# A change to a kernel

A Trainium2 kernel in Tile. Each change is traced through the code before it is run; then its result is given, and at the end why.

## The inputs

From the reference program:

~~~python
D_MODEL = 2048
BATCH = 1
SEQ = 512
DEPTH = 1
SGU_WIDTH = D_MODEL // 2
SGU_CHUNK = 128
SGU_GROUPS = 8
SGU_GROUP_DIM = SGU_WIDTH // SGU_GROUPS
HY_WIDTH = D_MODEL // 2
HY_ORDER = 2
HY_SHORT = 3
HY_EMB = 33
HY_BANDS = (HY_EMB - 1) // 2
HY_FILTER_HIDDEN = 64
HY_DIRS = 2
HY_DECAY_TARGET = 1e-2
HY_FAST_DECAY = 0.3
HY_SLOW_DECAY = 1.5
HY_FILTER_INIT_SCALE = 0.05
N_BRANCHES = 2
D_FF = 4 * D_MODEL
IN_WIDTH = 2 * SGU_WIDTH + (HY_ORDER + 1) * HY_WIDTH + N_BRANCHES * D_MODEL
N_MOD = 6
DEEPNORM_ALPHA = (2.0 * DEPTH) ** 0.25
DEEPNORM_BETA = (8.0 * DEPTH) ** -0.25
LN_EPS = 1e-5
kernel_name = "hybrid_gmlp_hyena_deepnorm_adaln_block"
~~~

The reference program's inputs, by name, type and shape:

~~~text
x: float32 [1, 512, 2048]
c: float32 [1, 2048]
w_ada: float32 [1, 2048, 12288]
b_ada: float32 [1, 12288]
w_in: float32 [1, 2048, 9216]
b_in: float32 [1, 9216]
sgu_ln_g: float32 [1, 1024]
sgu_ln_b: float32 [1, 1024]
sgu_w: float32 [1, 8, 128, 128]
sgu_b: float32 [1, 8, 128]
hy_conv_w: float32 [1, 3, 3072]
hy_conv_b: float32 [1, 3072]
hy_w1: float32 [1, 33, 64]
hy_b1: float32 [1, 64]
hy_w2: float32 [1, 64, 64]
hy_b2: float32 [1, 64]
hy_freq: float32 [1, 64]
hy_w3: float32 [1, 64, 4096]
hy_skip: float32 [1, 2, 1024]
w_branch_a: float32 [1, 1024, 2048]
w_branch_b: float32 [1, 1024, 2048]
w_o: float32 [1, 2048, 2048]
b_o: float32 [1, 2048]
ln1_g: float32 [1, 2048]
ln1_b: float32 [1, 2048]
w_m1: float32 [1, 2048, 8192]
b_m1: float32 [1, 8192]
w_m2: float32 [1, 8192, 2048]
b_m2: float32 [1, 2048]
ln2_g: float32 [1, 2048]
ln2_b: float32 [1, 2048]
~~~

## The kernel

This version passes the check below.

~~~python
import math
from contextlib import ExitStack
import numpy as np
import concourse.bass as bass
import concourse.tile as tile
from concourse import mybir
from concourse._compat import with_exitstack
from concourse.masks import make_identity
F32 = mybir.dt.float32
F32R = mybir.dt.float32r
AF = mybir.ActivationFunctionType
OP = mybir.AluOpType
PSUM = bass.MemoryType.PSUM
DRAM = bass.MemoryType.DRAM
P = 128
D = 2048
L = 512
KC = D // P
W = 1024
FF = 8192
SLAB = 8
NSLAB = FF // (SLAB * P)
HID = 64
EMB = 33
LN_EPS = 1e-5
ALPHA = 2.0 ** 0.25
N2 = 2 * L
TWO_PI = 2.0 * math.pi
C1 = 6.28125
C2 = float(np.float32(np.round((TWO_PI - C1) * 2.0 ** 21) / 2.0 ** 21))
C3 = float(np.float32(TWO_PI - C1 - C2))
MAGIC = 1.5 * 2.0 ** 23
@with_exitstack
def block_kernel(ctx: ExitStack, tc: tile.TileContext, t):
    nc = tc.nc
    const = ctx.enter_context(tc.tile_pool(name="const", bufs=1))
    heap = ctx.enter_context(tc.tile_pool(name="heap", bufs=39))
    actp = ctx.enter_context(tc.tile_pool(name="actp", bufs=KC))
    wts = ctx.enter_context(tc.tile_pool(name="wts", bufs=3))
    small = ctx.enter_context(tc.tile_pool(name="small", bufs=2))
    dram = ctx.enter_context(tc.tile_pool(name="dram", bufs=1, space=DRAM))
    psum = ctx.enter_context(tc.tile_pool(name="psum", bufs=8, space=PSUM))
    ALL = slice(0, L)
    HALVES = slice(0, L // 2), slice(L // 2, L)
    def slot(name, dt=F32):
        return heap.tile([P, 512], dt, name=name, tag="slot")
    def slot_pair(name):
        return slot(name + "h", F32R), slot(name + "l", F32R)
    def act_pair(kc):
        both = actp.tile([P, 1024], F32R, name=f"act{kc}", tag="act")
        return both[:, 0:512], both[:, 512:1024]
    def bank(name):
        return psum.tile([P, 512], F32, name=name, tag="bank")
    def f32(ap):
        return ap.bitcast(F32)
    def load(dst, src):
        nc.sync.dma_start(dst, src)
        return dst
    def split(src, hi, lo):
        nc.scalar.copy(hi, src)
        nc.vector.tensor_tensor(lo, src, f32(hi), op=OP.subtract)
    def blocks():
        w_in, w_o, w1, w2 = t["w_in"], t["w_o"], t["w_m1"], t["w_m2"]
        for kp in range(8):
            for cg in (4, 5):
                yield w_in, cg, kp
        def groups():
            for cg in (6, 7, 8, 9, 14):
                yield w_in, cg
            for cg in range(4):
                if cg < 3:
                    yield w_in, 15 + cg
                yield t["w_b"], cg
            for cg in (2, 3, 10, 0, 1):
                yield w_in, cg
            for cg in range(4):
                yield t["w_a"], cg
                if cg < 3:
                    yield w_in, 11 + cg
            for cg in (0, 1, 2, 3, 3):
                yield w_o, cg
            for s in range(NSLAB):
                n = SLAB // 4
                if s == 0:
                    yield w1, 0
                for cg in range(n):
                    yield w1, s * n + cg
                for cg in (0, 1, 2, 3) if s < NSLAB - 1 else (0, 1, 2, 3, 3):
                    yield w2, s * 4 + cg
        for w, cg in groups():
            for kp in range(w.shape[1]):
                yield w, cg, kp
    class Weights:
        def __init__(self):
            self.blocks = blocks()
            self.raw, self.ready, self.ahead, self.done = [], [], 1, False
        def load(self):
            w, cg, kp = next(self.blocks, (None, 0, 0))
            if w is None:
                self.done = True
                return
            raw = wts.tile([P, 1024], F32, name="wraw", tag="wraw")
            load(raw, w[cg, kp])
            self.raw.append((raw, (w.name, cg, kp)))
        def take(self, w, cg, kp):
            while self.raw and len(self.ready) <= self.ahead:
                raw, what = self.raw.pop(0)
                hi = wts.tile([P, 1024], F32R, name="whi", tag="whi")
                lo = wts.tile([P, 1024], F32R, name="wlo", tag="wlo")
                split(raw, hi, lo)
                self.ready.append((hi, lo, what))
                self.load()
            hi, lo, what = self.ready.pop(0)
            assert what == (w.name, cg, kp), (what, w.name, cg, kp)
            return hi, lo
    weights = Weights()
    background = []
    def dense_steps(out, w, cg, pairs, act, tok=ALL, by_token=False, stages=None, tail=False):
        n = tok.stop - tok.start
        full = [bank(f"d{i}") for i in range(4)]
        out.extend(b[:, :n] for b in full)
        def products(i, kp, hi, lo):
            for j in range(2):
                kc = 2 * kp + j
                ah, al = act[kc]
                first, last = kc == 0, kc == 2 * pairs - 1
                if by_token:
                    s = slice(i * P, (i + 1) * P)
                    c = slice(512 * j, 512 * (j + 1))
                    terms = (ah[:, s], hi[:, c]), (ah[:, s], lo[:, c]), (al[:, s], hi[:, c])
                else:
                    s = slice(512 * j + i * P, 512 * j + (i + 1) * P)
                    terms = (hi[:, s], ah[:, tok]), (hi[:, s], al[:, tok]), (lo[:, s], ah[:, tok])
                for m, (a, b) in enumerate(terms):
                    nc.tensor.matmul(out[i], a, b, start=first and m == 0, stop=last and m == 2)
                if not tail or kp < pairs - 2:
                    yield
        kept = []
        for kp in range(pairs):
            hi, lo = weights.take(w, cg, kp)
            if tail and kp >= pairs - 2:
                kept.append((kp, hi, lo))
                if len(kept) == 2:
                    for i in range(4):
                        for k_ in kept:
                            for _ in products(i, *k_):
                                pass
                        for f in (stages or {}).get("tail", ()) if i == 1 else ():
                            f()
            else:
                live = [products(i, kp, hi, lo) for i in range(4)]
                for _ in range(2):
                    for g in live:
                        next(g)
            for f in (stages or {}).get(kp, ()):
                f()
            if background:
                background.pop(0)()
            yield
    def dense(*args, **kw):
        out = []
        for _ in dense_steps(out, *args, **kw):
            pass
        return out
    def rstd_of(var):
        ve, sd, y, q, r = (small.tile(list(var.shape), F32, name=f"rs{k}", tag=f"rs{k}") for k in range(5))
        nc.vector.tensor_scalar(ve, var, LN_EPS, None, op0=OP.add)
        nc.scalar.activation(sd, ve, AF.Sqrt)
        nc.vector.reciprocal(y, sd)
        nc.vector.tensor_mul(q, y, y)
        nc.vector.tensor_mul(q, q, ve)
        nc.vector.tensor_scalar(q, q, -0.5, 1.5, op0=OP.mult, op1=OP.add)
        nc.vector.tensor_mul(r, y, q)
        return r
    def cload(name, shape):
        return load(const.tile(list(shape), F32, name="c_" + name), t[name])
    hw1 = cload("hw1", (EMB, HID))
    featT = load(slot("featT")[:EMB], t["featT"])
    hcol = cload("hcol", (HID, 3))
    hw2 = cload("hw2", (HID, HID))
    bada = cload("bada", (P, 6, KC))
    cond = const.tile([P, D], F32, name="cond")
    for h in range(4):
        c_ = slice(512 * h, 512 * (h + 1))
        load(cond[:, c_], t["c"][:, c_].broadcast_to([P, 512]))
    ident = const.tile([P, P], F32, name="ident")
    make_identity(nc, ident)
    inv_d = const.tile([P, 1], F32, name="inv_d")
    nc.vector.memset(inv_d, 1.0 / D)
    mean4 = const.tile([P, P], F32, name="mean4")
    nc.vector.memset(mean4, 1.0 / 512.0)
    dots = const.tile([P, 6, KC, 2], F32, name="dots")
    mod = const.tile([P, 6, KC], F32, name="mod")
    class Modulation:
        def __init__(self, order, room=lambda: 0):
            self.order, self.raw, self.room = [(m, kc, h) for m, kc in order for h in range(2)], [], room
        def load(self):
            early = sum(r[0] for r in self.raw)
            more = early < min(self.room(), 8)
            if self.order and (more or len(self.raw) - early < 3):
                m, kc, h = self.order.pop(0)
                if more:
                    raw = actp.tile([P, 1024], F32, name="araw", tag="act")
                else:
                    raw = wts.tile([P, 1024], F32, name="araw", tag="araw")
                load(raw, t["ada"][m, kc, h])
                self.raw.append((more, raw, m, kc, h))
        def step(self):
            _, raw, m, kc, h = self.raw.pop(0)
            nc.vector.scalar_tensor_tensor(raw, raw, 1.0, cond[:, 1024 * h:1024 * (h + 1)], op0=OP.mult,
                                           op1=OP.mult, accum_out=dots[:, m, kc, h:h + 1])
            if len(self.raw) < 8:
                self.load()
    def mod_sum(m, kc):
        nc.vector.tensor_tensor(mod[:, m, kc], dots[:, m, kc, 0], dots[:, m, kc, 1], op=OP.add)
        nc.vector.tensor_tensor(mod[:, m, kc], mod[:, m, kc], bada[:, m, kc], op=OP.add)
    spec = dram.tile([2, 2, 4, 2, P, 512], F32, name="spec")
    hfb = const.tile([HID, 2], F32, name="hfb")
    nc.vector.tensor_scalar(hfb, hcol[:, 0:2], hcol[:, 2:3], None, op0=OP.mult)
    class Sine:
        def __init__(self, w, x, hid, out):
            self.out = out[:HID]
            ps = bank("flt")
            nc.tensor.matmul(ps[:HID], w, x, start=True, stop=True)
            nc.scalar.activation(self.out, ps[:HID], AF.Identity, bias=hfb[:, hid:hid + 1], scale=hcol[:, 2:3])
        def finish(self):
            s, k, x = self.out, slot("sine_k")[:HID], slot("sine_x")[:HID]
            nc.vector.tensor_scalar(k, s, 1.0 / TWO_PI, MAGIC, op0=OP.mult, op1=OP.add)
            for c in (C1, C2, C3):
                nc.vector.tensor_scalar(x, k, -MAGIC, -c, op0=OP.add, op1=OP.mult)
                nc.vector.tensor_tensor(s, s, x, op=OP.add)
            nc.vector.tensor_scalar(s, s, math.pi, -math.pi, op0=OP.min, op1=OP.max)
            nc.scalar.activation(s, s, AF.Sin)
            return s
    def table(name, tiles):
        out = [load(slot(name), t[name][i]) for i in range(tiles)]
        def columns(k):
            return out[k // 4][:, k % 4 * P:(k % 4 + 1) * P]
        return columns
    class Forward:
        def __init__(self, src, cs):
            self.src, self.cs = src, cs
        def minus(self, out, a, b):
            if self.cs:
                nc.vector.scalar_tensor_tensor(out, a, -1.0, b, op0=OP.mult, op1=OP.add)
            else:
                nc.vector.tensor_tensor(out, a, b, op=OP.subtract)
        def even(self):
            ee = bank("f_ee")
            nc.tensor.matmul(ee, fc(4 * self.cs), self.src[0], start=True, stop=True)
            self.e0, self.ea = slot("bf_e0"), slot("bf_ea")
            nc.scalar.copy(self.e0, ee)
            self.eo = bank("f_eo")
            nc.tensor.matmul(self.eo, fc(4 * self.cs + 1), self.src[2], start=True, stop=True)
        def odd(self):
            self.o = []
            for cols in ((2, 3), (6, 8)) if self.cs == 0 else ((6, 7), (2, 9)):
                o = bank("f_o")
                for i, k in enumerate(cols):
                    nc.tensor.matmul(o, fc(k), self.src[2 * i + 1], start=(i == 0), stop=(i == 1))
                self.o.append(o)
        def sums(self, tiles):
            nc.vector.tensor_tensor(self.ea, self.e0, self.eo, op=OP.add)
            self.minus(self.e0, self.e0, self.eo)
            for half, e in enumerate((self.ea, self.e0)):
                o = self.o[half]
                nc.vector.tensor_tensor(tiles[half], e, o, op=OP.add)
                self.minus(tiles[2 + half], e, o)
    PARTS = [(o, hf, cs) for o, hf in ((1, 1), (1, 0), (0, 0), (0, 1)) for cs in range(2)]
    class Filters:
        def __init__(self):
            self.one = Sine(hw1, featT, 0, slot("sine"))
            self.a2 = slot("sine")
            nc.gpsimd.memset(self.a2[HID:], 0.0)
            nc.gpsimd.memset(self.a2[HID:HID + 1, 0:1], 1.0)
            self.src, self.stores, self.kept, self.win = [], [], {}, []
        def middle(self):
            self.two = Sine(hw2, self.one.finish(), 1, self.a2)
        def ready(self):
            self.two.finish()
            self.a2 = self.a2.rearrange("h (p k) -> h k p", k=4)
        def fetch(self, n):
            o, hf, cs = PARTS[n]
            if cs == 0:
                w = [slot("w3") for _ in range(2)]
                for d in range(2):
                    load(w[d][:HID], t["w3"][o, hf, d])
                both = slot("w3p")
                load(both[HID:HID + 1], t["skip"][o, hf:hf + 1])
                self.raw = w, both
            if n == 0:
                for i in (2, 3, 0, 1):
                    self.win.append(load(actp.tile([P, 1024], F32, name="win", tag="act"), t["win"][i]))
        def mixed(self, n):
            if n % 2 == 0:
                self.w, self.sum = self.raw
                wf, wb = (w[:HID] for w in self.w)
                nc.gpsimd.tensor_tensor(self.sum[:HID], wf, wb, op=OP.add)
                nc.gpsimd.tensor_tensor(wf, wf, wb, op=OP.subtract)
        def taps(self, n):
            hf, cs = PARTS[n][1:]
            k, w = (HID, self.w[0]) if cs else (HID + 1, self.sum)
            src = []
            for cl in range(4):
                ps = bank("flt")
                nc.tensor.matmul(ps, self.a2[:k, cl, :], w[:k], start=True, stop=True)
                x = slot("flt")
                nc.scalar.copy(x, ps)
                win = self.win[2 * (1 - hf) + cl // 2][:, cl % 2 * 512:(cl % 2 + 1) * 512]
                nc.gpsimd.tensor_tensor(x, x, win, op=OP.mult)
                src.append(x)
            self.src.append(src)
        def store(self):
            for dst, x in self.stores:
                nc.sync.dma_start(dst, x)
            self.stores = []
        def transform(self, n):
            o, hf, cs = PARTS[n]
            sp = [slot("spec") for _ in range(4)]
            if o or hf:
                self.stores.extend((spec[o, hf, i, cs], sp[i]) for i in range(4))
            else:
                self.kept[hf, cs] = sp
            fw = Forward(self.src.pop(0), cs)
            fw.even()
            fw.odd()
            fw.sums(sp)
    h1 = []
    def first_input(kc, xt):
        mod_sum(slice(0, 2), kc)
        hi, lo = act_pair(kc)
        sc, sh = mod[:, 1, kc:kc + 1], mod[:, 0, kc:kc + 1]
        nc.scalar.activation(hi, xt, AF.Identity, bias=sh, scale=sc)
        nc.scalar.activation(xt, xt, AF.Identity, bias=sh, scale=sc)
        nc.gpsimd.tensor_tensor(lo, xt, f32(hi), op=OP.subtract)
        h1.append((hi, lo))
    def short_conv(ps, which, hf):
        out = []
        for i in range(4):
            n = 8 * which + 4 * hf + i
            z, y = slot("hz"), slot("hy")
            nc.scalar.activation(z, ps[i], AF.Identity, bias=bin_c[:, 16 + n:17 + n], scale=1.0)
            nc.scalar.activation(y, ps[i], AF.Identity, bias=cb[:, n:n + 1], scale=hcw[:, n, 1:2])
            nc.vector.scalar_tensor_tensor(y[:, 1:], z[:, :L - 1], hcw[:, n, 0:1], y[:, 1:],
                                           op0=OP.mult, op1=OP.add)
            nc.vector.scalar_tensor_tensor(y[:, :L - 1], z[:, 1:], hcw[:, n, 2:3], y[:, :L - 1],
                                           op0=OP.mult, op1=OP.add)
            out.append(y)
        return out
    flt = Filters()
    silu = [slot("silu") for _ in range(4)]
    quarters = [cond[:, 512 * h:512 * (h + 1)] for h in range(4)]
    for s_, c_ in zip(silu, quarters):
        nc.scalar.activation(s_, c_, AF.Sigmoid)
    ada = Modulation(((m, kc) for kc in range(KC) for m in range(2)), lambda: KC - 2 - len(h1) - len(flt.win))
    for _ in range(3):
        ada.load()
    flt.fetch(0)
    flt.middle()
    for s_, c_ in zip(silu, quarters):
        nc.vector.tensor_tensor(c_, c_, s_, op=OP.mult)
    for m in (1, 4):
        nc.vector.tensor_scalar(bada[:, m], bada[:, m], 1.0, None, op0=OP.add)
    flt.ready()
    xt = []
    def x_load():
        if len(xt) < KC:
            xt.append(load(slot("xT"), t["xT"][len(xt)]))
    def x_chunk():
        x_load()
        for _ in range(4):
            ada.step()
        first_input(len(h1), xt[len(h1)])
    x_load()
    fc = table("fwd", 3)
    for _ in range(5):
        ada.load()
    flt.mixed(0)
    flt.taps(0)
    for n in range(8):
        if n < 6:
            flt.fetch(n + 2)
        if n < 7:
            flt.mixed(n + 1)
            flt.taps(n + 1)
        x_chunk()
        if n < 7:
            flt.store()
        flt.transform(n)
        if n >= 5:
            weights.load()
    flt.win = []
    ps_v = [], []
    two = [dense_steps(ps, t["w_in"], 4 + i, 8, h1) for i, ps in enumerate(ps_v)]
    yv = []
    for kp in range(8):
        x_chunk()
        for i, group in enumerate(two):
            next(group)
            if kp == 7:
                next(group, None)
                yv.append(short_conv(ps_v[i], 0, i))
        if kp == 1:
            bin_c = cload("bin", (P, 72))
            hcw = cload("hcw", (P, 24, 4))
            cb = const.tile([P, 24], F32, name="cb")
        if kp == 4:
            nc.vector.tensor_tensor(cb, hcw[:, :, 1], bin_c[:, 16:40], op=OP.mult)
            nc.vector.tensor_tensor(cb, cb, hcw[:, :, 3], op=OP.add)
    flt.store()
    weights.ahead = 2
    def to_tokens(src, cl, dst):
        ps = bank("tr")
        for i in range(4):
            nc.tensor.transpose(ps[:, i * P:(i + 1) * P], src[i].rearrange("c (p k) -> c k p", k=4)[:, cl, :], ident)
        x = slot("tok")
        nc.scalar.copy(x, ps)
        dst.append(x)
    class Conv:
        def __init__(self, o, hf):
            self.o, self.hf, self.u, self.c, self.s, self.k = o, hf, [], [], [], []
        def odd(self):
            self.fw = [Forward(self.u, cs) for cs in range(2)]
            got = []
            for cs in range(2):
                one, three, x, y = bank("f_1"), bank("f_3"), slot("odd"), slot("odd")
                nc.tensor.matmul(three, fc(4 * cs + 3), self.u[3], start=True, stop=True)
                nc.scalar.copy(x, three)
                nc.tensor.matmul(one, fc(4 * cs + 2), self.u[1], start=True, stop=True)
                nc.vector.tensor_tensor(y, one, x, op=OP.add)
                nc.vector.tensor_tensor(x, one, x, op=OP.subtract)
                got.append((y, x))
            (ca, sb), (sa, cb) = got
            self.fw[0].o, self.fw[1].o = (ca, cb), (sa, sb)
        def even(self, cs):
            fw, out = self.fw[cs], (self.c, self.s)[cs]
            fw.even()
            out.extend([slot("fw"), slot("fw"), *fw.o])
            fw.sums(out)
        def fetch(self, i):
            if self.o or self.hf:
                self.k.append([load(slot("spec"), spec[self.o, self.hf, i, cs]) for cs in range(2)])
            else:
                self.k.append([flt.kept[self.hf, cs][i] for cs in range(2)])
        def times(self, i):
            ck, sk = self.k[i]
            c_, s_, x = self.c[i], self.s[i], slot("prod")
            nc.vector.tensor_tensor(x, s_, sk, op=OP.mult)
            nc.vector.tensor_tensor(sk, c_, sk, op=OP.mult)
            nc.vector.tensor_tensor(c_, c_, ck, op=OP.mult)
            nc.vector.tensor_tensor(s_, s_, ck, op=OP.mult)
            nc.vector.tensor_tensor(c_, c_, x, op=OP.subtract)
            nc.vector.tensor_tensor(s_, s_, sk, op=OP.add)
        def fold(self, part):
            def both(a, b):
                s = slot("sum")
                nc.vector.tensor_tensor(s, a, b, op=OP.add)
                nc.vector.tensor_tensor(a, a, b, op=OP.subtract)
                return s, a
            if part < 2:
                x = (self.c, self.s)[part]
                a, am = both(x[0], x[2])
                b, bm = both(x[1], x[3])
            if part == 0:
                self.ce, self.co = both(a, b)
                self.ca, self.cb = am, bm
            elif part == 1:
                self.so, self.se = both(am, bm)
                self.sa, self.sb = a, b
            else:
                x1, x3 = both(self.ca, self.sb)
                y1, y3 = both(self.sa, self.cb)
                self.y = (self.ce, self.se), (x1, y1), (self.co, self.so), (x3, y3)
    COLUMN = 0, 2, 1, 3
    def inverse(y, cl, gate, dst):
        ps = bank("inv")
        for cs in range(2):
            nc.tensor.matmul(ps, ic(4 * cs + COLUMN[cl]), y[cl][cs], start=(cs == 0), stop=(cs == 1))
        nc.vector.tensor_tensor(gate, ps, gate, op=OP.mult)
        dst.append(gate)
    Bp = []
    def inverse_T(conv, i, gate):
        s = slice(i * P, (i + 1) * P)
        ps = bank("inv2")
        for cl in range(4):
            for cs in range(2):
                nc.tensor.matmul(ps[:, cl * P:(cl + 1) * P], conv.y[cl][cs][:, s], ic(4 * cs + COLUMN[cl]),
                                 start=(cs == 0), stop=(cs == 1))
        g = gate.rearrange("c (p k) -> c p k", k=4)
        nc.vector.tensor_tensor(g, ps.rearrange("c (k p) -> c p k", k=4), g, op=OP.mult)
        bh, bl = slot_pair("B")
        split(gate, bh, bl)
        Bp.append((bh, bl))
    def do(f, *args):
        return lambda: f(*args)
    c1, c2 = [Conv(0, hf) for hf in range(2)], [Conv(1, hf) for hf in range(2)]
    xg = [], []
    def into(conv, src):
        return {1: [do(to_tokens, src, cl, conv.u) for cl in range(2)],
                2: [do(to_tokens, src, cl, conv.u) for cl in range(2, 4)],
                3: [do(conv.odd)], 4: [do(conv.even, 0), do(conv.fetch, 0)], 5: [do(conv.even, 1), do(conv.fetch, 1)],
                6: [do(conv.times, 0), do(conv.fetch, 2)], 7: [do(conv.times, 1), do(conv.fetch, 3)]}
    def between(conv):
        return {0: [do(conv.times, 2)], 1: [do(conv.times, 3)], 2: [do(conv.fold, 0)], 3: [do(conv.fold, 1)],
                4: [do(conv.fold, 2)]}
    def out_of(conv, gate, dst, after):
        return {1: [do(to_tokens, gate, cl, dst) for cl in range(2)],
                2: [do(to_tokens, gate, cl, dst) for cl in range(2, 4)],
                3: [lambda: [inverse(conv.y, cl, dst[cl], got) for cl in (0, 2)]],
                4: [lambda: [inverse(conv.y, cl, dst[cl], got) for cl in (1, 3)], lambda: after.u.extend(dst)],
                6: [do(after.odd)], 7: [do(after.even, 0)]}
    def merged(*parts):
        out = {}
        for p_ in parts:
            for k, v in p_.items():
                out.setdefault(k, []).extend(v)
        return out
    got = []
    yx0 = short_conv(dense(t["w_in"], 6, 8, h1, stages=into(c1[0], yv[0])), 1, 0)
    yx1 = short_conv(dense(t["w_in"], 7, 8, h1, stages=merged(between(c1[0]), into(c1[1], yv[1]))), 1, 1)
    ic = table("inv", 2)
    def last(conv):
        return {1: [do(conv.even, 1), do(conv.fetch, 0)], 2: [do(conv.times, 0), do(conv.fetch, 1)],
                3: [do(conv.times, 1), do(conv.fetch, 2)], 4: [do(conv.times, 2), do(conv.fetch, 3)],
                5: [do(conv.times, 3)], 6: [do(conv.fold, 0)], 7: [do(conv.fold, 1), do(conv.fold, 2)]}
    def back(conv, gates, first):
        return {first + i: [do(inverse_T, conv, i, gates[i])] for i in range(4)}
    x20 = short_conv(dense(t["w_in"], 8, 8, h1, stages=merged(
        between(c1[1]), out_of(c1[0], yx0, xg[0], c2[0]))), 2, 0)
    x21 = short_conv(dense(t["w_in"], 9, 8, h1, stages=merged(last(c2[0]), out_of(c1[1], yx1, xg[1], c2[1]))), 2, 1)
    ada = Modulation((m, kc) for m in (2, 4, 3, 5) for kc in range(KC))
    def gate(branch, cg, stages=None):
        ps = dense(t["w_in"], 10 + 4 * branch + cg, 8, h1, stages=stages)
        out = []
        for i in range(4):
            n = 40 + 16 * branch + 4 * cg + i
            s_ = slot("sg")
            nc.scalar.activation(s_, ps[i], AF.Sigmoid, bias=bin_c[:, n:n + 1], scale=1.0)
            out.append(s_)
        return out
    gates = [gate(1, 0, merged(last(c2[1]), back(c2[0], x20, 2)))]
    for _ in range(3):
        ada.load()
    background.extend([ada.step] * 96 + [lambda: (ada.step(), ada.step())] * 16)
    mix = []
    for cg in range(4):
        if cg < 3:
            gates.append(gate(1, cg + 1, back(c2[1], x21, 1) if cg == 0 else None))
        sg = gates.pop(0)
        ps = dense(t["w_b"], cg, 4, Bp)
        for i in range(4):
            nc.vector.tensor_tensor(sg[i], sg[i], ps[i], op=OP.mult)
            mix.append(sg[i])
    zv = [[None, None] for _ in range(4)]
    mv = const.tile([P, 4, 2], F32, name="mv")
    st = const.tile([P, 4, 2, 6], F32, name="st")
    for hf in range(2):
        bb = load(slot("bvb"), t["b_v"][hf:hf + 1].broadcast_to([P, 512]))
        ps = dense(t["w_in"], 2 + hf, 8, h1, by_token=True)
        for i in range(4):
            zv[i][hf] = slot(f"zv{i}{hf}")
            nc.vector.tensor_tensor(zv[i][hf], ps[i], bb, op=OP.add)
        for i in range(4):
            nc.scalar.activation(zv[i][hf], zv[i][hf], AF.Gelu)
        for i in range(4):
            nc.vector.bn_stats(st[:, i, hf], zv[i][hf])
    def normed():
        for i in range(4):
            nc.vector.bn_aggr(mv[:, i], st[:, i])
        return rstd_of(mv[:, :, 1])
    def norm_rows(hf):
        return [load(slot("sln"), t[n][hf:hf + 1].broadcast_to([P, 512])) for n in ("sgu_g", "sgu_lb")]
    def norm(hf, i):
        (lg, lb), z = ln_rows[hf], zv[i][hf]
        nc.vector.tensor_scalar(z, z, mv[:, i, 0:1], rv[:, i:i + 1], op0=OP.subtract, op1=OP.mult)
        nc.vector.tensor_tensor(z, z, lg, op=OP.mult)
        nc.vector.tensor_tensor(z, z, lb, op=OP.add)
    def rows(hf):
        sgu_rows[hf] = load(slot("sw"), t["sgu_w"][hf]), load(slot("sb"), t["sgu_b"][hf:hf + 1].broadcast_to([P, 512]))
    def spatial(hf, k, out):
        sw, sb = sgu_rows[hf]
        s = slice(k * P, (k + 1) * P)
        ps = bank("mix")
        for i in range(4):
            nc.tensor.matmul(ps[:, i * P:(i + 1) * P], zv[i][hf][:, s], sw[:, s], start=True, stop=True)
        m_ = slot("mixed")
        nc.vector.tensor_tensor(m_.rearrange("c (n q) -> c n q", n=4), ps.rearrange("c (n q) -> c n q", n=4),
                                sb[:, None, s].to_broadcast([P, 4, P]), op=OP.add)
        out.append(m_)
    Ap = []
    mixed = [], []
    sgu_rows = [None, None]
    rv = normed()
    ln_rows = [norm_rows(hf) for hf in range(2)]
    stages = {1 + i: [do(norm, 0, i)] for i in range(4)}
    stages.update({5: [do(norm, 1, 0)], 6: [do(norm, 1, 1), do(rows, 0)], 7: [do(norm, 1, 2), do(norm, 1, 3)]})
    sg = gate(0, 0, stages)
    for hf in range(2):
        stages = {k: [do(spatial, k // 3, i, mixed[k // 3]) for i in (2 * (k % 3) - 2, 2 * (k % 3) - 1)]
                  for k in (1, 2, 4, 5)} if hf == 0 else {}
        if hf == 0:
            stages[3] = [do(rows, 1)]
        ps = dense(t["w_in"], hf, 8, h1, stages=stages)
        for i in range(4):
            u, n = slot("u"), 4 * hf + i
            nc.scalar.activation(u, ps[i], AF.Gelu, bias=bin_c[:, n:n + 1], scale=1.0)
            nc.vector.tensor_tensor(mixed[hf][i], mixed[hf][i], u, op=OP.mult)
        for u in mixed[hf]:
            Ap.append(slot_pair("A"))
            split(u, *Ap[-1])
    mp = []
    def parts(kc):
        hi, lo = act_pair(kc)
        split(mix[kc], hi, lo)
        mp.append((hi, lo))
    for cg in range(4):
        if cg:
            sg = gate(0, cg)
        ps = dense(t["w_a"], cg, 4, Ap,
                   stages={k: [do(parts, 3 * k + j) for j in range(3)] for k in range(4)} if cg == 3 else None)
        for i in range(4):
            m_ = mix[4 * cg + i]
            nc.vector.tensor_tensor(sg[i], sg[i], ps[i], op=OP.mult)
            nc.vector.tensor_tensor(m_, m_, sg[i], op=OP.add)
    assert not background
    for m in (2, 4, 3, 5):
        mod_sum(m, slice(0, KC))
    for kc in range(12, KC):
        parts(kc)
    class Norm:
        def __init__(self):
            self.s, self.s2, self.shift = slot("ln_s"), slot("ln_s2"), slot("ln_k")
            self.rs, self.mr = slot("ln_r"), slot("ln_m")
        def first(self, chunks):
            tot = slot("ln_t")
            nc.vector.tensor_tensor(tot, chunks[0], chunks[1], op=OP.add)
            for c_ in chunks[2:]:
                nc.vector.tensor_tensor(tot, tot, c_, op=OP.add)
            ps = bank("ln_shift")
            nc.tensor.matmul(ps, mean4, tot, start=True, stop=True)
            nc.scalar.copy(self.shift, ps)
        def shifted(self, c_):
            nc.vector.tensor_tensor(c_, c_, self.shift, op=OP.subtract)
        def add(self, chunks, fresh=False, tok=ALL):
            s, s2 = self.s[:, tok], self.s2[:, tok]
            sq = []
            for c_ in chunks:
                sq.append(s2 if fresh and not sq else slot("ln_sq")[:, tok])
                nc.scalar.activation(sq[-1], c_, AF.Square)
            for i, c_ in enumerate(chunks):
                if fresh and i == 0:
                    nc.gpsimd.tensor_copy(s, c_)
                else:
                    nc.gpsimd.tensor_tensor(s, s, c_, op=OP.add)
                    nc.vector.tensor_tensor(s2, s2, sq[i], op=OP.add)
        def sums(self, tok):
            ps = bank("ln_ps")
            for k, acc in enumerate((self.s, self.s2)):
                for i in range(2):
                    c0 = tok.start + i * P
                    nc.tensor.matmul(ps[:, 2 * k + i:2 * k + i + 1], acc[:, c0:c0 + P], inv_d, start=True, stop=True)
            m = small.tile([P, 4], F32, name="ln_m", tag="ln_m")
            nc.vector.tensor_copy(m, ps[:, 0:4])
            v = small.tile([P, 2], F32, name="ln_v", tag="ln_v")
            nc.vector.tensor_mul(v, m[:, 0:2], m[:, 0:2])
            nc.vector.tensor_tensor(v, m[:, 2:4], v, op=OP.subtract)
            nc.vector.tensor_scalar(v, v, 0.0, None, op0=OP.max)
            r = rstd_of(v)
            nc.vector.scalar_tensor_tensor(m[:, 0:2], m[:, 0:2], -1.0, r, op0=OP.mult, op1=OP.mult)
            self.cols = r, m
        def spread(self, tok):
            ps = bank("ln_b")
            for k, src in enumerate(self.cols):
                for i in range(2):
                    c0 = (2 * k + i) * P
                    nc.tensor.matmul(ps[:, c0:c0 + P], src[:, i:i + 1].to_broadcast([P, P]), ident,
                                     start=True, stop=True)
            nc.scalar.copy(self.rs[:, tok], ps[:, 0:256])
            nc.scalar.copy(self.mr[:, tok], ps[:, 256:512])
        def scale(self, x, tok):
            nc.vector.tensor_tensor(x, x, self.rs[:, tok], op=OP.mult)
        def move(self, x, tok, eng):
            eng.tensor_tensor(x, x, self.mr[:, tok], op=OP.add)
    warm = small.tile([P, 1], F32, name="warm", tag="warm")
    nc.scalar.activation(warm, inv_d, AF.Sqrt)
    cols = cload("cols", (P, 6, KC))
    bm1 = cload("bm1", (P, FF // P))
    b_o, ln1_g, ln1_b, b_m2, ln2_g, ln2_b = (cols[:, i] for i in range(6))
    lnc = const.tile([P, 5, KC], F32, name="lnc")
    gbo, a2, s2, ag, ab = (lnc[:, i] for i in range(5))
    g1, sc2, sh2, g2 = mod[:, 2], mod[:, 4], mod[:, 3], mod[:, 5]
    nc.vector.tensor_mul(gbo, g1, b_o)
    nc.vector.tensor_mul(a2, ln1_g, sc2)
    nc.vector.tensor_mul(s2, ln1_b, sc2)
    nc.vector.tensor_tensor(s2, s2, sh2, op=OP.add)
    nc.vector.tensor_scalar(ag, ln1_g, ALPHA, None, op0=OP.mult)
    nc.vector.tensor_mul(ab, g2, b_m2)
    nc.vector.scalar_tensor_tensor(ab, ln1_b, ALPHA, ab, op0=OP.mult, op1=OP.add)
    r1 = []
    ln1 = Norm()
    def residual_load(cg):
        r1.extend(load(slot("xr"), t["xT"][n]) for n in range(4 * cg, 4 * cg + 4))
    def residual(n):
        nc.scalar.activation(r1[n], r1[n], AF.Identity, bias=gbo[:, n:n + 1], scale=ALPHA)
    def add_to(ln, ps, gate_, cg, count, tok=ALL):
        xs = [r1[n][:, tok] for n in range(4 * cg, 4 * cg + 4)]
        for i, x in enumerate(xs):
            nc.vector.scalar_tensor_tensor(x, ps[i], gate_[:, 4 * cg + i:4 * cg + i + 1], x, op0=OP.mult, op1=OP.add)
        if count:
            ln.add(xs, tok=tok)
    def first_group(ln):
        ln.first(r1[:4])
        for x in r1[:4]:
            ln.shifted(x)
        ln.add(r1[:4], True)
    h2 = []
    def normal_1(k, tok):
        if len(h2) <= k < KC:
            h2.append(act_pair(k))
        j = k - 2
        if j >= 0:
            x = r1[j][:, tok]
            hi, lo = (h[:, tok] for h in h2[j])
            h = slot("h2")[:, tok]
            nc.gpsimd.tensor_scalar(h, x, a2[:, j:j + 1], s2[:, j:j + 1], op0=OP.mult, op1=OP.add)
            nc.scalar.activation(hi, x, AF.Identity, bias=s2[:, j:j + 1], scale=a2[:, j:j + 1])
        if k < KC:
            ln1.scale(r1[k][:, tok], tok)
            ln1.move(r1[k][:, tok], tok, nc.gpsimd)
        if j >= 0:
            nc.vector.tensor_tensor(lo, h, f32(hi), op=OP.subtract)
    def normal_stages(tok, first, k0):
        return {k: [do(normal_1, i, tok) for i in range(k0 + 2 * (k - first), min(k0 + 2 * (k - first) + 2, KC + 2))]
                for k in range(first, 8)}
    for cg in range(4):
        stages = {2: [do(residual, 4 * cg + i) for i in range(4)]}
        if cg == 0:
            stages[0] = [do(residual_load, 0)]
            stages[4] = stages.pop(2)
        if cg < 3:
            stages[5] = [do(residual_load, cg + 1)]
        if cg == 1:
            stages[2] = stages[2] + [do(first_group, ln1)]
        if cg:
            stages[3] = [(lambda n=n: ln1.shifted(r1[n])) for n in range(4 * cg, 4 * cg + 4)]
        if cg < 3:
            add_to(ln1, dense(t["w_o"], cg, 8, mp, stages=stages), g1, cg, cg > 0)
        else:
            add_to(ln1, dense(t["w_o"], 3, 8, mp, HALVES[0], stages=stages, tail=True), g1, 3, True, HALVES[0])
    add_to(ln1, dense(t["w_o"], 3, 8, mp, HALVES[1], stages=merged(
        {2: [do(ln1.sums, HALVES[0])], 3: [do(ln1.spread, HALVES[0])]}, normal_stages(HALVES[0], 4, 0)), tail=True),
           g1, 3, True, HALVES[1])
    def hidden(ps, n0, f, tok=ALL):
        for i in range(4):
            n = n0 + i
            if len(f) <= i + n0 % SLAB:
                f.append(slot_pair("f"))
            fh, fl = (x[:, tok] for x in f[i + n0 % SLAB])
            r = slot("relu")[:, tok]
            nc.scalar.activation(r, ps[i], AF.Relu, bias=bm1[:, n:n + 1], scale=1.0)
            nc.scalar.activation(fh, r, AF.Square)
            nc.vector.tensor_tensor(r, r, r, op=OP.mult)
            nc.vector.tensor_tensor(fl, r, f32(fh), op=OP.subtract)
    def skip_path(k):
        nc.gpsimd.tensor_scalar(r1[k], r1[k], ag[:, k:k + 1], ab[:, k:k + 1], op0=OP.mult, op1=OP.add)
    def normal_2(k, tok):
        if k < KC:
            ln2.scale(r1[k][:, tok], tok)
        if 0 <= k - 1 < KC:
            ln2.move(r1[k - 1][:, tok], tok, nc.vector if k % 3 == 0 else nc.gpsimd)
        if k >= 2:
            x = r1[k - 2][:, tok]
            nc.scalar.activation(x, x, AF.Identity, bias=ln2_b[:, k - 2:k - 1], scale=ln2_g[:, k - 2:k - 1])
            nc.sync.dma_start(t["out"][k - 2][:, tok], x)
    w1, w2 = t["w_m1"], t["w_m2"]
    n1 = SLAB // 4
    for s in range(NSLAB):
        f = []
        for cg in range(n1):
            n0 = s * SLAB + 4 * cg
            if n0 == 0:
                hidden(dense(w1, 0, 8, h2, HALVES[0], stages=merged(
                    normal_stages(HALVES[0], 0, 8), {2: [do(ln1.sums, HALVES[1])], 4: [do(ln1.spread, HALVES[1])]},
                    normal_stages(HALVES[1], 5, 0))), 0, f, HALVES[0])
                hidden(dense(w1, 0, 8, h2, HALVES[1], stages=normal_stages(HALVES[1], 0, 6)), 0, f, HALVES[1])
            else:
                stages = {k: [do(skip_path, 2 * k + j) for j in range(2)] for k in range(8)} if n0 == 4 else None
                hidden(dense(w1, n0 // 4, 8, h2, stages=stages), n0, f)
        if s < NSLAB - 1:
            for cg in range(4):
                add_to(None, dense(w2, 4 * s + cg, SLAB // 2, f), g2, cg, False)
            continue
        ln2 = Norm()
        for cg in range(3):
            stages = {}
            if cg == 1:
                stages = {2: [do(first_group, ln2)], 3: [(lambda n=n: ln2.shifted(r1[n])) for n in range(4, 8)]}
            if cg == 2:
                stages = {k: [(lambda n=n: ln2.shifted(r1[n])) for n in range(8 + 2 * k, 10 + 2 * k)] for k in range(4)}
            add_to(ln2, dense(w2, 4 * s + cg, SLAB // 2, f, stages=stages), g2, cg, cg > 0)
        add_to(ln2, dense(w2, 4 * s + 3, SLAB // 2, f, HALVES[0], tail=True), g2, 3, True, HALVES[0])
        ps = dense(w2, 4 * s + 3, SLAB // 2, f, HALVES[1], tail=True,
                   stages={1: [do(ln2.sums, HALVES[0])], "tail": [do(ln2.spread, HALVES[0])] + [
                       do(normal_2, k, HALVES[0]) for k in range(3)]})
        add_to(ln2, ps, g2, 3, True, HALVES[1])
        for k in range(3, 6):
            normal_2(k, HALVES[0])
        ln2.sums(HALVES[1])
        for k in range(6, 11):
            normal_2(k, HALVES[0])
        ln2.spread(HALVES[1])
        for k in range(11, KC + 2):
            normal_2(k, HALVES[0])
        for k in range(KC + 2):
            normal_2(k, HALVES[1])
def _transforms():
    k, p = np.arange(128), np.arange(128)
    def angles(cl):
        return math.pi * (((2 * k[None, :] + 1) * (4 * p + cl)[:, None]) % (2 * N2)) / N2
    cols = [fn(angles(cl)) for fn in (np.cos, np.sin) for cl in (0, 2, 1, 3)]
    fwd = np.zeros((3, 128, 512), np.float32)
    inv = np.zeros((2, 128, 512), np.float32)
    for i, m in enumerate(cols + [-cols[7], -cols[3]]):
        fwd[i // 4, :, i % 4 * 128:(i % 4 + 1) * 128] = m
        if i < 8:
            inv[i // 4, :, i % 4 * 128:(i % 4 + 1) * 128] = m.T / L
    return fwd, inv
def _features():
    f = np.float32
    tt = np.linspace(0.0, 1.0, L).astype(f)[:, None]
    omega = f(2.0 * math.pi) * np.arange(L, dtype=f)[:, None] / f(L)
    bands = np.linspace(1e-4, (EMB - 1) // 2 - 1, (EMB - 1) // 2).astype(f)[None, :]
    arg = (bands * omega).astype(f)
    feats = np.concatenate([tt, np.cos(arg), -np.sin(arg)], axis=-1).astype(f)
    lo, hi = math.log(1e-2) / 1.5, math.log(1e-2) / 0.3
    deltas = np.abs(np.linspace(lo, hi, W)).astype(f)[None, :]
    win = np.exp((-tt * deltas).astype(f)).astype(f)
    return np.ascontiguousarray(feats.T), win
def _blocks(w, pairs_last=True):
    k, n = w.shape
    a = w.reshape(k // 256, 2, 128, n // 512, 512).transpose(3, 0, 2, 1, 4)
    return np.ascontiguousarray(a).reshape(n // 512, k // 256, 128, 1024)
def _layout(x, c, w_ada, b_ada, w_in, b_in, sgu_ln_g, sgu_ln_b, sgu_w, sgu_b,
            hy_conv_w, hy_conv_b, hy_w1, hy_b1, hy_w2, hy_b2, hy_freq, hy_w3, hy_skip,
            w_branch_a, w_branch_b, w_o, b_o, ln1_g, ln1_b,
            w_m1, b_m1, w_m2, b_m2, ln2_g, ln2_b):
    con = np.ascontiguousarray
    col = lambda v: con(v.reshape(-1, 128).T)
    feats, win = _features()
    fwd, inv = _transforms()
    a = {}
    a["c"] = con(c)
    a["featT"], a["fwd"], a["inv"] = feats, fwd, inv
    a["win"] = con(win.reshape(128, 2, 2, 2, 512).transpose(3, 1, 0, 2, 4)).reshape(4, 128, 1024)
    a["hw1"], a["hw2"] = con(hy_w1[0]), con(hy_w2[0])
    a["hcol"] = con(np.stack([hy_b1[0], hy_b2[0], hy_freq[0]], axis=1))
    a["w3"] = con(hy_w3[0].reshape(HID, 2, 2, 2, 512).transpose(2, 3, 1, 0, 4))
    a["skip"] = con(hy_skip[0].reshape(2, 2, 512))
    a["xT"] = con(x[0].T).reshape(KC, 128, L)
    a["ada"] = con(w_ada[0].T.reshape(6, KC, 128, 2, 1024).transpose(0, 1, 3, 2, 4))
    a["bada"] = con(b_ada[0].reshape(6, KC, 128).transpose(2, 0, 1))
    a["w_in"] = _blocks(w_in[0])
    a["bin"] = col(b_in[0])
    a["b_v"] = con(b_in[0][W:2 * W]).reshape(2, 512)
    cw = np.concatenate([hy_conv_w[0], hy_conv_b[0][None]], axis=0)
    a["hcw"] = con(cw.reshape(4, 24, 128).transpose(2, 1, 0))
    a["sgu_g"], a["sgu_lb"] = con(sgu_ln_g[0]).reshape(2, 512), con(sgu_ln_b[0]).reshape(2, 512)
    a["sgu_w"] = con(sgu_w[0].reshape(2, 4, 128, 128).transpose(0, 3, 1, 2)).reshape(2, 128, 512)
    a["sgu_b"] = con(sgu_b[0]).reshape(2, 512)
    a["w_a"], a["w_b"], a["w_o"] = _blocks(w_branch_a[0]), _blocks(w_branch_b[0]), _blocks(w_o[0])
    vecs = np.stack([b_o[0], ln1_g[0], ln1_b[0], b_m2[0], ln2_g[0], ln2_b[0]])
    a["cols"] = con(vecs.reshape(6, KC, 128).transpose(2, 0, 1))
    a["w_m1"], a["bm1"] = _blocks(w_m1[0]), col(b_m1[0])
    m2 = w_m2[0].reshape(NSLAB, SLAB // 2, 2, 128, 4, 512).transpose(0, 4, 1, 3, 2, 5)
    a["w_m2"] = con(m2).reshape(NSLAB * 4, SLAB // 2, 128, 1024)
    return a
def kernel(**inputs):
    import concourse.bacc as _bacc
    from concourse.bass_utils import run_bass_kernel_spmd as _run
    arrays = _layout(**{k: np.asarray(v) for k, v in inputs.items()})
    nc = _bacc.Bacc("TRN2", target_bir_lowering=False, num_devices=1)
    t, feed = {}, {}
    for name, a in arrays.items():
        feed[f"in_{name}"] = a
        t[name] = nc.dram_tensor(f"in_{name}", a.shape, mybir.dt.from_np(a.dtype), kind="ExternalInput").ap()
    t["out"] = nc.dram_tensor("out_0", (KC, 128, L), F32, kind="ExternalOutput").ap()
    with tile.TileContext(nc) as tc:
        with tc.manual_schedule():
            block_kernel(tc, t)
    r = _run(nc, [feed], core_ids=[0])
    return np.ascontiguousarray(np.asarray(r.results[0]["out_0"]).reshape(D, L).T)[None]
~~~

## The check

Each version is built for the chip and then run in the instruction-level simulator with its race detector on. The run must end, and the outputs must be finite and agree with the reference within bounds. A version can fail by a data race, a semaphore race, a deadlock, NaN or inf, wrong values, a read of memory that it has not written, or a refusal by the build. The simulator fills memory that was never written with NaN and refuses most reads of bytes that still belong to an earlier tile. Tile gives a tile its slot at its first write; tiles of one tag take their slots in the order in which the code first writes them, while other ready work may be reordered; a deadlock over slots is found when the kernel is built. The race detector takes semaphore waits and drains, with what follows from them, as order. Queue order serves between TensorE's matmuls and transposes, except in the row-tile case below; on another engine it does not order a compute instruction's write after an earlier compute instruction's read, whatever the distance. It also counts as data races, when nothing orders them, two engines on one PSUM bank and 32-partition quadrant, reads included; two matmuls from different row tiles of one tiling mode into one bank and quadrant; and two Pool instructions in which different Q7 cores both read or both write the same 16 partitions, the cores being counted from each operand's start partition. A wait on an engine's compute instruction covers its earlier compute instructions. Most reads of SBUF or PSUM bytes last written under another tensor's name are refused, padding included.

## Change 1, to the kernel above

~~~diff
--- before.py
+++ after.py
@@ -102,7 +102,7 @@
             raw = wts.tile([P, 1024], F32, name="wraw", tag="wraw")
             load(raw, w[cg, kp])
             self.raw.append((raw, (w.name, cg, kp)))
-        def take(self, w, cg, kp):
+        def prepare(self):
             while self.raw and len(self.ready) <= self.ahead:
                 raw, what = self.raw.pop(0)
                 hi = wts.tile([P, 1024], F32R, name="whi", tag="whi")
@@ -110,6 +110,8 @@
                 split(raw, hi, lo)
                 self.ready.append((hi, lo, what))
                 self.load()
+        def take(self, w, cg, kp):
+            self.prepare()
             hi, lo, what = self.ready.pop(0)
             assert what == (w.name, cg, kp), (what, w.name, cg, kp)
             return hi, lo
@@ -288,8 +290,8 @@
                 both = slot("w3p")
                 load(both[HID:HID + 1], t["skip"][o, hf:hf + 1])
                 self.raw = w, both
-            if n == 0:
-                for i in (2, 3, 0, 1):
+            if n in (0, 2):
+                for i in (2, 3) if hf else (0, 1):
                     self.win.append(load(actp.tile([P, 1024], F32, name="win", tag="act"), t["win"][i]))
         def mixed(self, n):
             if n % 2 == 0:
@@ -317,14 +319,16 @@
         def transform(self, n):
             o, hf, cs = PARTS[n]
             sp = [slot("spec") for _ in range(4)]
-            if o or hf:
-                self.stores.extend((spec[o, hf, i, cs], sp[i]) for i in range(4))
-            else:
-                self.kept[hf, cs] = sp
             fw = Forward(self.src.pop(0), cs)
             fw.even()
             fw.odd()
-            fw.sums(sp)
+            def finish():
+                fw.sums(sp)
+                if o or hf:
+                    self.stores.extend((spec[o, hf, i, cs], sp[i]) for i in range(4))
+                else:
+                    self.kept[hf, cs] = sp
+            return finish
     h1 = []
     def first_input(kc, xt):
         mod_sum(slice(0, 2), kc)
@@ -352,7 +356,7 @@
     quarters = [cond[:, 512 * h:512 * (h + 1)] for h in range(4)]
     for s_, c_ in zip(silu, quarters):
         nc.scalar.activation(s_, c_, AF.Sigmoid)
-    ada = Modulation(((m, kc) for kc in range(KC) for m in range(2)), lambda: KC - 2 - len(h1) - len(flt.win))
+    ada = Modulation(((m, kc) for kc in range(KC) for m in range(2)), lambda: KC - 2 - len(h1) - (4 if flt.win else 0))
     for _ in range(3):
         ada.load()
     flt.fetch(0)
@@ -383,18 +387,23 @@
         if n < 7:
             flt.mixed(n + 1)
             flt.taps(n + 1)
+        sums = flt.transform(n)
         x_chunk()
+        if n == 0:
+            x_chunk()
         if n < 7:
             flt.store()
-        flt.transform(n)
+        sums()
         if n >= 5:
             weights.load()
+    weights.prepare()
     flt.win = []
     ps_v = [], []
     two = [dense_steps(ps, t["w_in"], 4 + i, 8, h1) for i, ps in enumerate(ps_v)]
     yv = []
     for kp in range(8):
-        x_chunk()
+        if kp < 7:
+            x_chunk()
         for i, group in enumerate(two):
             next(group)
             if kp == 7:
~~~

### Trace

1. Hunks in order.
 - `take` is split, and `prepare` gets its loop (tags `wraw`, `whi`, `wlo`, 3 slots each).
 - `fetch` loads the windows in two pairs, at n 0 and 2 (tag `act`, 16 slots).
 - `transform` issues its matmuls and the `e0` copy, and returns `finish`, which does the sums and registers stores or `kept` (banks, tag `slot`).
 - The `room` lambda subtracts 4 whenever `flt.win` is non-empty.
 - In the n loop, `transform` precedes `x_chunk`, n 0 runs two chunks, and `sums()` follows the store.
 - `weights.prepare()` runs after the loop.
 - The kp loop skips the chunk at kp 7.

2. Does `prepare` disturb block order or slots? `weights.load()` at n = 5, 6, 7 fills `raw` with three blocks. With `ahead` 1, `prepare` splits block 0 (ready 1) and loads block 3 into the `wraw` slot that the split released. It then splits block 1 (ready 2) and loads block 4. The condition `len(self.ready) <= self.ahead` is now 2 <= 1, so it stops. The first `take` splits nothing and pops block 0, leaving ready at 1, as the old first `take` did. The second `take` splits block 2 while block 0's products are already issued, so `whi` needs three slots at most. The assert sees (w_in,4,0), (w_in,5,0) in turn. No difference remains after the first take.

3. Do the windows arrive under the right index? PARTS is (1,1,0), (1,1,1), (1,0,0), (1,0,1), (0,0,0), (0,0,1), (0,1,0), (0,1,1). `fetch(0)` has hf 1 and appends t["win"][2], [3]. `fetch(2)`, called in trip n = 0, has hf 0 and appends [0], [1]. `taps` uses `2 * (1 - hf) + cl // 2`: hf 1 reads list entries 0 and 1, hf 0 reads 2 and 3. The first use of entry 2 is `taps(2)` in trip n = 1, after `fetch(2)`. `fetch(1)` is never called and `fetch(3)` appends nothing. The list is [2,3,0,1] as before.

4. Could `act` run out, since the second pair is written later and h1 grows faster? Before the loop 3 early `araw` tiles are loaded, then two windows, then 5 more early ones (room 14 - 0 - 4 = 10, cap 8): 8 + 2 = 10 slots. Trip 0 adds two windows, giving 12. The first chunk keeps early at 8 and adds a pair, giving 13. The second chunk has room 9, keeps 8, and ends at 4 + 8 + 2 = 14. In trip 1 room is 8, early 8, and after `first_input` the total is 15. With h1 = 3 room is 7; the next four steps pop at least one early tile, because at most 3 entries of the FIFO are from tag `araw`. So early falls to the room before the next pair: 4 + 3 + 7 = 14, then 15. The same bound holds through trip 7, where h1 goes 8 to 9 with early at most 2. The maximum is 15 of 16.

5. End of that count: the windows' last reader is `taps(7)` in trip 6, so clearing `flt.win` after the loop frees nothing too soon. In the kp loop h1 + early stays at 14, or 15 right after a pair. With h1 = 13 early falls to at most 1 before the next pair. With h1 = 14 the queue holds at most 4 entries, and the chunk's four steps pop them all. Pairs 15 and 16 then fit exactly in the 16 slots.

6. Does the chunk count match? Trips give 2 + 7 = 9 pairs, and kp 0 to 6 give 7 more: 16. `dense_steps` at kp reads `act[2 * kp]` and `act[2 * kp + 1]`. At kp 0 there are 10 pairs, and at kp 6 there are 16, so kp 7 finds h1[14] and h1[15]. `ada` holds 64 raws and 16 chunks of four steps use 64, so no pop hits an empty list. `x_load` stops at 16; xt[k+1] is loaded in chunk k, and xt[0] before the loop. `mod_sum` for kc reads dots written by exactly those four steps.

7. Banks: `transform` now leaves `eo` and two `o` banks live across `x_chunk`, and `ee` is released by its copy. `x_chunk` writes no PSUM, and the next `taps` comes after `sums()`. At most 4 of 8 banks are live, plus the `taps` banks whose readers are already issued. Could a matmul group be cut open? `odd` runs start and stop for both banks before returning, and the sums only read them. Two engines on one bank remain ordered by the tracked dependencies on the same tiles.

8. Heap slots: `sp` and `ea` take slots only at their first write inside `sums`. The moved `e0` adds one slot across the chunk. In trip 4, after `fetch(6)` and `taps(5)`: a2 and fwd 4, new w3 set 3, old w[0] at most 1, src 8, pending spec 4, e0 1, x 2, total 23. After the store, sp adds 4 and ea 1, still under 39. Trip 7: fwd 3, kept 12, src 4, x 2, e0 and ea 2, sp 4, total 27. Every later slot is freed by something issued earlier, so no cycle arises.

9. Are the stores still right? Trip n stores what trip n-1's `finish` appended, and the list is emptied before `sums()` appends again. Trip 3's tiles go out in trip 4; trips 4 to 7 give `kept` for (0,0), (0,1), (1,0), (1,1). Each `finish` captures its own `sp`, `fw`, `o`, `hf`, so both destinations and sources are per call. DRAM `spec` reads in `Conv.fetch` come far later, and their RAW edge is tracked on the tile.

10. Same-engine neighbours: GpSimd sees the windows' multiplies next to `first_input` subtracts, as before the change, all starting at partition 0, so each Q7 core keeps its own partitions. On VectorE the modulation products precede the sums; the one tie to earlier data is the `e0` copy on ScalarE, which is a tracked dependency. The Trainium skill's DVE page warns that its DRAIN does not order a read after a write; here the waits come from tile tracking, and the moved block carries no hand-placed wait.

11. Weighing: no step reaches a failure. The riskiest new access is the `act` allocation with two chunks in trip 0, and it is closed by `lambda: KC - 2 - len(h1) - (4 if flt.win else 0)`, which reserves the late windows and holds the peak at 15 before the final exact fit. The forecast is that values and order stay intact and the version passes.

Verdict before the run: it passes the check (chance of passing: 92 in 100).

### Result

The version passed the check.

## Why change 1 passed

A near version read memory that it had not written, or went out of bounds:

~~~text
RuntimeError: Attempt to read data for sbuf tensor spec_238 (id: 58) accessed memory that's uninitialized
~~~

From that version to this one:

~~~diff
--- before.py
+++ after.py
@@ -320,12 +320,14 @@
             o, hf, cs = PARTS[n]
             sp = [slot("spec") for _ in range(4)]
-            if o or hf:
-                self.stores.extend((spec[o, hf, i, cs], sp[i]) for i in range(4))
-            else:
-                self.kept[hf, cs] = sp
             fw = Forward(self.src.pop(0), cs)
             fw.even()
             fw.odd()
-            return lambda: fw.sums(sp)
+            def finish():
+                fw.sums(sp)
+                if o or hf:
+                    self.stores.extend((spec[o, hf, i, cs], sp[i]) for i in range(4))
+                else:
+                    self.kept[hf, cs] = sp
+            return finish
     h1 = []
     def first_input(kc, xt):
~~~

The easiest place to break is the store of the spectrum tiles. The loop now runs `sums = flt.transform(n)`, then `x_chunk()`, then `flt.store()` for n < 7, then `sums()`. The four `sp` tiles get their bytes only in `fw.sums(sp)`, so nothing may put them in `self.stores` before this trip's `flt.store()` has run. Here `self.stores.extend(...)` stands inside `finish()`, after `fw.sums(sp)`. `flt.store()` therefore finds only tiles of an earlier trip, already written.

The near version extended the list inside `transform` and returned `lambda: fw.sums(sp)`. In trip 0 `flt.store()` already issues `nc.sync.dma_start(dst, x)` on four tiles that no instruction has written. The message names a `spec` tensor, `spec_238`, and an uninitialized read. It does not name the trip; trip 0 is likely. The rule comes from the check and the message, and here it means this: each `spec` tile must be written, in code order, before its store reads it. Tile's dependency tracking cannot order a read after a write that is issued later. Moving `self.kept` alongside was harmless, since its readers come after the loop. Chip behaviour of either version: not run.

The trace in hindsight. The forecast was right. Step 9 decided it: the list "is emptied before `sums()` appends again", which is exactly what the near version lacked.

Step 9 is false in "trips 4 to 7 give `kept` for (0,0), (0,1), (1,0), (1,1)": with `if o or hf`, only trips 4 and 5 fill `kept`, under (0,0) and (0,1). Trips 6 and 7 append 8 stores, issued by the `flt.store()` after the kp loop. Its "Trip n stores what trip n-1's `finish` appended" fails at n = 7, where no store runs.

Step 5's "In the kp loop h1 + early stays at 14" is only a ceiling. The kp loop starts with h1 = 9 and 2 early tiles, which is 11, and each step loads at most one tile for the one it pops, so the sum climbs from there.

Step 10's "the one tie to earlier data is the `e0` copy on ScalarE" is false: the deferred sums also read `self.eo` and the two `self.o` banks, which TensorE wrote before the chunk. Those ties are tracked on the tiles as well.

Step 8's "kept 12" is 8 kept plus 4 pending from trip 6; the total 27 stands.

Step 11 ranks the `act` slots as riskiest. The run settles that doubt too; the recounted peak of 15 before the final fit of 16 holds.

To carry over. When a computation is deferred into a returned closure, check that every list registration of its output tiles is deferred with it, and run the first trip by hand to see whether a flush falls between the registration and the write.
